# A change to a kernel

A Trainium2 kernel in raw Bass for eight cores. Each change is traced through the code before it is run; then its result is given, and at the end why.

## The inputs

From the reference program:

~~~python
D_MODEL = 1024
BATCH = 4
SEQ = 4096
DEPTH = 1
DEC_BATCH = 16
DEC_SEQ = 16
PAST_LEN = 4096
CHUNK = 64
D_MIX = D_MODEL
D_POOL = D_MIX // 2
D_CONV = D_MIX - D_POOL
POOL_WINDOWS = (2, 4, 8, 16)
N_POOL_GROUPS = len(POOL_WINDOWS)
POOL_GROUP = D_POOL // N_POOL_GROUPS
POOL_HIST = max(POOL_WINDOWS) - 1
CONV_WIDTH = 31
CONV_HIST = CONV_WIDTH - 1
D_IN = 2 * D_POOL + 3 * D_CONV
RMS_EPS = 1e-6
LN_EPS = 1e-5
kernel_name = "hymba_pool_conformer_stream"
def setup_inputs(seed: int = 0) -> dict:
    key = jax.random.key(seed)
    ks = jax.random.split(key, 16)
    f32 = jnp.float32
    nrm = lambda k, s: jax.random.normal(k, s, f32)
    return {
        'x_prompt': nrm(ks[0], (BATCH, SEQ, D_MODEL)),
        'x_sample': nrm(ks[1], (DEC_BATCH, DEC_SEQ, D_MODEL)),
        'cache_pool': nrm(ks[2], (DEPTH, DEC_BATCH, POOL_HIST, D_POOL)),
        'cache_conv': 0.5 * nrm(ks[3], (DEPTH, DEC_BATCH, CONV_HIST, D_CONV)),
        'norm_g': 1.0 + 0.05 * nrm(ks[4], (DEPTH, D_MODEL)),
        'w_in': nrm(ks[5], (DEPTH, D_MODEL, D_IN)) * D_MODEL ** -0.5,
        'pool_mix': nrm(ks[6], (DEPTH, N_POOL_GROUPS, POOL_GROUP, POOL_GROUP)) * POOL_GROUP ** -0.5,
        'pool_scale': 1.0 + 0.1 * nrm(ks[7], (DEPTH, D_POOL)),
        'dw_w': nrm(ks[8], (DEPTH, CONV_WIDTH, D_CONV)) * CONV_WIDTH ** -0.5,
        'dw_b': 0.02 * nrm(ks[9], (DEPTH, D_CONV)),
        'ln_g': 1.0 + 0.05 * nrm(ks[10], (DEPTH, D_CONV)),
        'ln_b': 0.02 * nrm(ks[11], (DEPTH, D_CONV)),
        'pw_w': nrm(ks[12], (DEPTH, D_CONV, D_CONV)) * D_CONV ** -0.5,
        'pw_b': 0.02 * nrm(ks[13], (DEPTH, D_CONV)),
        'w_out': nrm(ks[14], (DEPTH, D_MIX, D_MODEL)) * D_MIX ** -0.5,
        'final_g': 1.0 + 0.05 * nrm(ks[15], (D_MODEL,)),
    }
~~~

## The kernel

This version passes the check below. Parts that the changes do not touch are left out, as marked.

~~~python
import functools
from contextlib import ExitStack
import numpy as np
import concourse.bass as bass
import concourse.mybir as mybir
from concourse.bass_utils import run_bass_kernel_spmd
F32 = mybir.dt.float32
BF16 = mybir.dt.bfloat16
ALU = mybir.AluOpType
AF = mybir.ActivationFunctionType
class Sched:
    def __init__(self, nc):
# ... lines 13 to 20 left out
    def op(self, eng, fn, reads=(), writes=(), dma=None, batch=None):
# ... lines 22 to 38 left out
        if dma is not None and dma in self.last_dma and not same_batch:
            deps.add(self.last_dma[dma])
        deps.discard(idx)
        self.ops.append(dict(eng=eng, fn=fn, deps=deps, dma=dma, batch=batch))
# ... lines 43 to 53 left out
    def emit(self, stack):
# ... lines 55 to 59 left out
        cnt = {}
# ... lines 61 to 67 left out
        for i, o in enumerate(ops):
# ... lines 69 to 80 left out
            for sd, d in need.items():
                key = (o['eng'], sd)
                if waited.get(key, 0) < pos[d]:
                    waited[key] = pos[d]
                    w.append(d)
# ... lines 86 to 98 left out
        for st in cnt:
            nm = ('d_' + st[1]) if isinstance(st, tuple) else ('e_' + st)
            sems[st] = stack.enter_context(nc.semaphore(nm))
        nwait = 0
        for i, o in enumerate(ops):
            e = engs[o['eng']]
# ... lines 105 to 120 left out
NPH = 16
NQ = 4
TAU = 128
VT = 130
UT = 129
WINS = (2, 4, 8, 16)
NTAP = 31
NG = 64
GCH = 8
NCHUNK = 8
# ... lines 131 to 136 stand in the diff
        return nc.dram_tensor(name, list(shape), F32, kind="ExternalInput").ap()
    def dout(name, shape):
        return nc.dram_tensor(name, list(shape), F32, kind="ExternalOutput").ap()
    xp_d = din("xp", (2048, 1024))
    xh_d = din("xh", (64, 1024))
    cpool_d = din("cpool", (30, 512))
    cconv_d = din("cconv", (60, 512))
    win_d = din("w_in", (128, 20, 8, 128))
    wout_d = din("w_out", (128, 8, 1024))
    pww_d = din("pw_w", (128, 4, 512))
    pmw_d = din("pool_mix", (128, 4, 128))
    fg_d = din("final_g", (1, 1024))
    ng_d = din("norm_g", (1, 1024))
    rows_d = din("rows", (3, 512))
    wt_d = din("wtab", (128, NCHUNK, 384))
    pp_d = din("pp", (128, NPP))
# ... lines 153 to 155 left out
    sp_pool_d = dout("sp_pool", (15, 512))
    sp_conv_d = dout("sp_conv", (30, 512))
    ss_pool_d = dout("ss_pool", (30, 512))
    ss_conv_d = dout("ss_conv", (60, 512))
# ... lines 160 to 162 left out
    with ExitStack() as st:
        def at(off, name, shape, dt):
            n = 1
            for s_ in shape[1:]:
                n *= s_
            n *= 2 if dt == BF16 else 4
            off = (off + 31) // 32 * 32
            assert base + off + n <= top, (name, base + off + n, top)
            return nc.alloc_sbuf_tensor_at(name, list(shape), dt, offset=base + off), off + n
        o = 0
        HT, o = at(o, "HT", (128, NQ, 8, 512), BF16)
        z_win = o
        WIN, o = at(o, "WIN", (128, 20, 1024), BF16)
        WOUT, z = at(z_win, "WOUT", (128, 8, 1024), BF16)
        PWW, z = at(z, "PWW", (128, 4, 512), BF16)
# ... lines 178 to 185 left out
        z_u = o
        U, o = at(o, "U", (128, 4, NPH, UT), F32)
        CO, z = at(z_u, "CO", (128, NPH, 512), F32)
        assert z <= o
        z_a = o
        XA = []
        for k in range(4):
# ... lines 193 to 204 stand in the diff
        z_p = z
        PA, z = at(z, "PA", (128, NPH, UT), F32)
        PB, z = at(z, "PB", (128, NPH, UT), F32)
        o = max(o, z)
        SGC = [None, None]
        SGC[0], z = at(z_p, "SGC0", (128, 4, 512), F32)
        SGC[1], z = at(z, "SGC1", (128, 4, 512), F32)
        assert z <= o
        z_v = o
        VST = [None, None]
# ... lines 215 to 227 left out
        LT = [None, None, None]
        LT[0], z = at(z, "LT0", (128, 512), F32)
        LT[1], z = at(z, "LT1", (128, 512), F32)
        LT[2], z = at(z, "LT2", (128, 512), F32)
        assert z <= o
        z_w = o
        WT = [None, None, None]
# ... lines 235 to 242 stand in the diff
            XR[k], z = at(z, "XR%d" % k, (128, 1024), F32)
        LNO, z = at(z, "LNO", (128, 4, 512), BF16)
        o = max(o, z)
        GB, o = at(o, "GB", (128, 1024), F32)
        LNG, z = at(o - 4096, "LNG", (128, 512), F32)
        LNB, z = at(z, "LNB", (128, 512), F32)
        z_f = o
        STA, o = at(o, "STA", (64, 512), F32)
        STB, o = at(o, "STB", (64, 512), F32)
        FGB, z = at(z_f, "FGB", (128, 1024), F32)
        ID32, o = at(o, "ID32", (128, 128), F32)
        IDB, o = at(o, "IDB", (128, 128), BF16)
        PP, o = at(o, "PP", (128, NPP), F32)
        o = (o + 31) // 32 * 32
        NEGH, o = at(o, "NEGH", (128, 4), F32)
        STAT, o = at(o, "STAT", (128, 72), F32)
        BNS, o = at(o, "BNS", (128, 17, 6), F32)
        MV, o = at(o, "MV", (128, 17, 2), F32)
        RLN, o = at(o, "RLN", (128, 17), F32)
        o = (o + 31) // 32 * 32
        IOT, o = at(o, "IOT", (128, 16), F32)
        CNT, o = at(o, "CNT", (128, 16), F32)
        INV, o = at(o, "INV", (128, 4, 16), F32)
        T16, o = at(o, "T16", (128, 16), F32)
# ... lines 267 to 300 stand in the diff
            i = cnt['ps'] % 8
            cnt['ps'] += 1
            return i, 'PS%d' % i
        def r3(ap, a):
            return ap.rearrange("p (a b) -> p a b", a=a)
        def load(dst, src, key, chan, eng='sp', extra=()):
            S.op(eng, lambda e: e.dma_start(out=dst, in_=src), writes=[key] + list(extra), dma=chan)
        def act(out, in_, func, reads, writes, **kw):
            S.op('act', lambda e: e.activation(out=out, in_=in_, func=func, **kw), reads=reads, writes=writes)
        def tt(out, a, b, op, reads, writes, eng='dve'):
            S.op(eng, lambda e: e.tensor_tensor(out=out, in0=a, in1=b, op=op), reads=reads, writes=writes)
        def ts(out, a, s1, op0, reads, writes, s2=None, op1=None, eng='dve'):
            if op1 is None:
                S.op(eng, lambda e: e.tensor_scalar(out=out, in0=a, scalar1=s1, scalar2=None, op0=op0),
                     reads=reads, writes=writes)
            else:
                S.op(eng, lambda e: e.tensor_scalar(out=out, in0=a, scalar1=s1, scalar2=s2, op0=op0, op1=op1),
                     reads=reads, writes=writes)
        def stt(out, a, s, b, op0, op1, reads, writes):
            S.op('dve', lambda e: e.scalar_tensor_tensor(out=out, in0=a, scalar=s, in1=b, op0=op0, op1=op1),
                 reads=reads, writes=writes)
        def mm(out, lhsT, rhs, start, stop, reads, writes):
            S.op('pe', lambda e: e.matmul(out, lhsT=lhsT, rhs=rhs, start=start, stop=stop),
                 reads=reads, writes=writes)
        def tr(out, in_, ident, reads, writes):
            S.op('pe', lambda e: e.transpose(out=out, in_=in_, identity=ident), reads=reads, writes=writes)
        MU, MVB, MVA, MGP, MGC = 8, 0, 4, 12, 16
        wkey = {}
        def load_win(lo, hi, chan):
            for m in range(lo, hi):
                wkey[m] = 'WIN%d' % lo
            S.op('pool', lambda e: e.dma_start(out=WIN[:, lo:hi, :],
                                               in_=win_d[:, lo:hi].rearrange("p m k c -> p m (k c)")),
                 writes=['WIN%d' % lo], dma=chan)
        def wk(m, k):
# ... lines 336 to 343 stand in the diff
            return STAT[:, c:c + 1], 'ST%d' % c
        def rms(i, xt, xk, a, npart, junk, junkk):
            ss, ssk = stat(i, a)
            rs, rsk = stat(i, a + 1)
            S.op('act', lambda e: e.activation(out=junk, in_=xt, func=AF.Square, scale=1.0 / 32.0,
                                               accum_out=ss[0:npart, :]),
                 reads=[xk, 'STAT'], writes=[ssk, junkk])
            ts(ss[0:npart, :], ss[0:npart, :], EPS_RMS, ALU.add, [ssk], [ssk])
            tt(rs[0:npart, :], ss[0:npart, :], NEGH[0:npart, 0:1], ALU.pow, [ssk, 'NEGH', 'STAT'], [rsk], eng='pool')
            return rs, rsk
# ... lines 354 to 364 stand in the diff
            n = 64 if p == 'h' else 128
            h = hg_of[p]
            b, bk = psum()
            for k in range(8):
                tr(PSH[b][:, k * n:(k + 1) * n], HG[h][0:n, k * 128:(k + 1) * 128], IDB[0:n, 0:n],
                   ['HG%d' % h, 'IDB'], [bk])
            if p == 'h':
                act(HTH[:], r3(PSH[b][:, 0:512], 8), AF.Copy, [bk], ['HTH'])
            else:
                q, pq = p // 4, p % 4
                act(HT[:, q, :, pq * 128:(pq + 1) * 128], r3(PSH[b], 8), AF.Copy, [bk], ['HT%d' % p])
        def proj(q, m):
            b, bk = psum()
            if q == 'h':
                n = 64 if m < 12 else 32
                for k in range(8):
                    mm(PSB_[b][:, 0:n], wk(m, k), HTH[:, k, 0:n], k == 0, k == 7, [wkey[m], 'HTH'], [bk])
            else:
                hk = ['HT%d' % (4 * q + j) for j in range(4)]
                for k in range(8):
                    mm(PSB_[b][:], wk(m, k), HT[:, q, k, :], k == 0, k == 7, [wkey[m]] + hk, [bk])
            return PSB_[b], bk
        def u_unit(q, c):
            acc, bk = proj(q, MU + c)
            if q == 'h':
                act(US[:, c, :, 16:32], r3(acc[:, 0:32], 2), AF.Copy, [bk], ['USn%d' % c])
                act(U[:, c, :, 0:1], acc[:, 32:64].rearrange("p (a b) -> p a b", b=2)[:, :, 1:2], AF.Copy,
# ... lines 392 to 397 stand in the diff
                act(THH[:, c, :], acc[:, 0:64], AF.Tanh, [bk], ['THH%d' % c], scale=0.5)
                acc2, bk2 = proj(q, MVA + c)
                stt(VS32[:, c, :, 32:48], r3(THH[:, c, 0:32], 2), 1.0, r3(acc2[:, 0:32], 2), ALU.add, ALU.mult,
                    [bk2, 'THH%d' % c], ['VSn%d' % c])
                stt(VH[:, c, :, :], THH[:, c, 32:64].rearrange("p (a b) -> p a b", b=2), 1.0,
                    acc2[:, 32:64].rearrange("p (a b) -> p a b", b=2), ALU.add, ALU.mult,
                    [bk2, 'THH%d' % c], ['VH%d' % c])
                return
            t = cnt['th'] % 2
            cnt['th'] += 1
            act(TH[t][:], acc[:], AF.Tanh, [bk], ['TH%d' % t], scale=0.5)
            acc2, bk2 = proj(q, MVA + c)
            s = q % 2
            th3, ac3 = r3(TH[t][:], 4), r3(acc2[:], 4)
            stt(VST[s][:, c, :, 2:VT], th3, 1.0, ac3, ALU.add, ALU.mult, [bk2, 'TH%d' % t], ['VST%dc%d' % (s, c)])
            v32 = V32T[:, c, :].rearrange("p (t a) -> p a t", t=2)[:, 4 * q:4 * q + 4, :]
            stt(v32, th3[:, :, 126:128], 1.0, ac3[:, :, 126:128], ALU.add, ALU.mult,
                [bk2, 'TH%d' % t], ['V32T%d_%d' % (q, c)])
        def v_halo(q):
            s = q % 2
            S.op('pool', lambda e: e.tensor_copy(out=VST[s][:, :, :, 0:2], in_=VH[:, :, 4 * q:4 * q + 4, :]),
                 reads=['VH%d' % c for c in range(4)], writes=['VST%dh' % s])
        def v_shuffle(q):
            s = q % 2
            S.op('sp', lambda e: e.dma_start(
                out=vd_d[q].rearrange("(c p) x -> p c x", p=128), in_=VST[s][:].rearrange("p c a x -> p c (a x)")),
                reads=['VST%dc%d' % (s, c) for c in range(4)] + ['VST%dh' % s], writes=['VD%d' % q], dma='vw%d' % s)
            S.op('sp', lambda e: e.dma_start(
                out=VS[32 * q:32 * q + 32, :, :],
                in_=vd_d[q].rearrange("(g j) (a x) -> (j a) g x", j=8, a=4)),
                reads=['VD%d' % q], writes=['VS%d' % q], dma='vr%d' % s)
        def add(out, a, b, rd, wr):
            tt(out, a, b, ALU.add, rd, wr)
        def pool_init():
            for t, k in ((PA, 'PA'), (PB, 'PB')):
                S.op('dve', lambda e, t=t: e.memset(t[:, :, 0:1], 0.0), writes=[k])
        def pool_group(c):
            uk = ['U%dq%d' % (c, q) for q in range(4)] + ['U%dh' % c]
            u3 = U[:, c]
# ... lines 437 to 440 left out
            def level(dst, dk, src, sk, k):
                add(dst[:, k:16, :], src[:, k:16, :], src[:, 0:16 - k, :], sk, [dk])
                add(dst[:, 0:k, 1:UT], src[:, 0:k, 1:UT], src[:, 16 - k:16, 0:TAU], sk, [dk])
            def last(src, sk):
                stt(PL[:, c, :, :], src[:, :, 1:UT], 1.0 / WINS[c], u3[:, :, 1:UT], ALU.mult, ALU.subtract,
                    sk + uk, ['PL%d' % c])
                tt(T16[:], src[:, :, 1:2].rearrange("p a b -> p (a b)"), INV[:, c, :], ALU.mult,
                   sk + ['INV%d' % c], ['T16'])
                tt(PL[:, c, :, 0:1].rearrange("p a b -> p (a b)"), T16[:],
                   u3[:, :, 1:2].rearrange("p a b -> p (a b)"), ALU.subtract, ['T16'] + uk, ['PL%d' % c])
            n = 0
            while k < WINS[c]:
                dst, dk = bufs[n % 2]
                n += 1
                items.append(functools.partial(level, dst, dk, src, sk, k))
                src, sk = dst, [dk]
                k *= 2
            items.append(functools.partial(last, src, sk))
            return items
        def pool_sample():
            for m, w in enumerate(WINS):
# ... lines 462 to 464 left out
                bufs = [(PSA, 'PSA'), (PSB, 'PSB')]
# ... lines 466 to 476 left out
                stt(r3(PLS[:, m, :], 2), src[:, :, 16:32], 1.0 / w, us[:, :, 16:32], ALU.mult, ALU.subtract,
                    sk + uk, ['PLS%d' % m])
        def gp_unit(q, c):
            acc, bk = proj(q, MGP + c)
            b, pk = psum()
            if q == 'h':
                act(SGPH[:, c, :], acc[:, 0:32], AF.Silu, [bk], ['SGPH%d' % c])
                mm(PSB_[b][:, 0:32], PMW[:, c, :], PLS[:, c, :], True, True, ['PMW', 'PLS%d' % c], [pk])
                stt(MIXPH[:, c, :], PSB_[b][:, 0:32], PP[:, c:c + 1], SGPH[:, c, :], ALU.mult, ALU.mult,
                    [pk, 'PP', 'SGPH%d' % c], ['MIXPH%d' % c])
                return
            s = cnt['sgp'] % 3
            cnt['sgp'] += 1
            act(SGP[s][:], acc[:], AF.Silu, [bk], ['SGP%d' % s])
            plq = PL[:, c, 4 * q:4 * q + 4, :].rearrange("p a b -> p (a b)")
            mm(PSB_[b][:], PMW[:, c, :], plq, True, True, ['PMW', 'PL%d' % c], [pk])
            stt(plq, PSB_[b][:], PP[:, c:c + 1], SGP[s][:], ALU.mult, ALU.mult,
                [pk, 'PP', 'SGP%d' % s], ['MIXP%d_%d' % (q, c)])
# ... lines 495 to 512 stand in the diff
            for hf in range(2):
                b, bk = psum()
                for gl in range(4):
                    g = ch * 8 + hf * 4 + gl
                    for bb in range(3):
                        mm(PSB_[b][:, gl * 128:(gl + 1) * 128], VS[:, g, 2 - bb:2 - bb + 128],
                           WT[s][:, (hf * 4 + gl) * 3 + bb, :], bb == 0, bb == 2,
                           vsk + ['WT%d_%d' % (s, j) for j in range(8)], [bk])
                c0 = (ch * 8 + hf * 4) * 8
                tt(CO[:, :, c0:c0 + 32].rearrange("p t (g j) -> p t g j", j=8),
                   PSB_[b][:].rearrange("p (g t j) -> p t g j", g=4, j=8),
                   DWB[:, c0:c0 + 32].rearrange("p (g j) -> p g j", j=8).unsqueeze(1).to_broadcast([128, 16, 4, 8]),
                   ALU.add, [bk, 'DWB'], ['CO%d_%d' % (ch, hf)])
        cok = ['CO%d_%d' % (ch, hf) for ch in range(8) for hf in range(2)]
        def conv_sample():
            for c in range(4):
                dw = PP[:, 21 + 31 * c:21 + 31 * c + 31]
                for s in range(2):
                    row = VS32[:, c, s, 2:33]
                    win = bass.AP(row.tensor, row.offset, [list(row.ap[0]), [1, 16], [1, NTAP]])
                    tt(PRODS[:, s], win, dw.unsqueeze(1).to_broadcast([128, 16, NTAP]), ALU.mult,
                       ['VSn%d' % c, 'VSh%d' % c, 'PP'], ['PRS'])
                S.op('dve', lambda e, c=c: e.tensor_reduce(
                    out=COS[:, c, :], in_=PRODS[:].rearrange("p s t k -> p (s t) k"),
                    axis=mybir.AxisListType.X, op=ALU.add),
                    reads=['PRS'], writes=['CS%d' % c])
                ts(COS[:, c, :], COS[:, c, :], 0.5, ALU.mult, ['CS%d' % c, 'PP'], ['CS%d' % c],
                   s2=PP[:, 4 + c:5 + c], op1=ALU.add)
        def ln_stats(q):
            for p in range(4 * q, 4 * q + 4):
                S.op('dve', lambda e, p=p: e.bn_stats(out=BNS[:, p, :], in_=CO[:, p, :]),
                     reads=cok, writes=['BNS%d' % p])
            for p in range(4 * q, 4 * q + 4):
                S.op('dve', lambda e, p=p: e.bn_aggr(out=MV[:, p, :], in_=BNS[:, p, :]),
                     reads=['BNS%d' % p], writes=['MV%d' % q])
            ln_rs(MV[:, 4 * q:4 * q + 4, 1:2].rearrange("p a b -> p (a b)"), RLN[:, 4 * q:4 * q + 4], 'MV%d' % q,
                  'RLN%d' % q, 128, 4)
        def ln_rs(var, rs, mk, rk, n, w):
            ts(rs, var, EPS_LN, ALU.add, [mk], [rk])
            tt(rs, rs, NEGH[0:n, 0:w], ALU.pow, [rk, 'NEGH'], [rk], eng='pool')
        def ln_apply_p(q, pq):
            p = 4 * q + pq
            ln_tile(CO[:, p, :], MV[:, p, 0:1], RLN[:, p:p + 1], 128, LNO[:, pq, :], 'LNO%d' % pq,
                    cok + ['MV%d' % q], 'RLN%d' % q)
        def ln_apply(q):
            for pq in range(4):
                ln_apply_p(q, pq)
        def ln_h():
            b, bk = psum()
            for c in range(4):
                tr(PSB_[b][0:32, c * 128:(c + 1) * 128], COS[:, c, :], ID32[:], ['CS%d' % c, 'ID32'], [bk])
            S.op('dve', lambda e: e.bn_stats(out=BNS[0:32, 16, :], in_=PSB_[b][0:32, :]), reads=[bk], writes=['BNS16'])
            S.op('dve', lambda e: e.bn_aggr(out=MV[0:32, 16, :], in_=BNS[0:32, 16, :]), reads=['BNS16'],
                 writes=['MVh'])
            ln_rs(MV[0:32, 16, 1:2], RLN[0:32, 16:17], 'MVh', 'RLNh', 32, 1)
            ln_tile(PSB_[b][0:32, :], MV[0:32, 16, 0:1], RLN[0:32, 16:17], 32, LNOH[:], 'LNOH', [bk, 'MVh'], 'RLNh')
        def lno_trans_h():
            b, bk = psum()
            for c in range(4):
                tr(PSH[b][:, c * 32:(c + 1) * 32], LNOH[:, c * 128:(c + 1) * 128], IDB[0:32, 0:32],
                   ['LNOH', 'IDB'], [bk])
            act(LNOTH[:].rearrange("p a b -> p (a b)"), PSH[b][:, 0:128], AF.Copy, [bk], ['THLNO'])
# ... lines 575 to 581 left out
        def lno_trans(q):
            for cc in range(2):
                b, bk = psum()
                for c in range(2):
                    for pq in range(4):
                        tr(PSH[b][:, c * 512 + pq * 128:c * 512 + pq * 128 + 128],
                           LNO[:, pq, (cc * 2 + c) * 128:(cc * 2 + c + 1) * 128], IDB[:],
                           ['LNO%d' % pq, 'IDB'], [bk])
                act(LNOT[:, cc * 2:cc * 2 + 2, :].rearrange("p a b -> p (a b)"), PSH[b], AF.Copy, [bk],
                    ['LNOT%d' % cc])
        def pw(q):
            s = q if q == 'h' else q % 2
            n = 32 if q == 'h' else 512
            src = LNOTH if q == 'h' else LNOT
            for m in range(4):
                b, bk = psum()
                for c in range(4):
                    mm(PSB_[b][:, 0:n], PWW[:, c, m * 128:(m + 1) * 128], src[:, c, 0:n], c == 0, c == 3,
                       ['PWW', 'THLNO' if q == 'h' else 'LNOT%d' % (c // 2)], [bk])
                dst = MIXCH[:, m, :] if q == 'h' else MIXC[s][:, m, :]
                sg = SGCH[:, m, :] if q == 'h' else SGC[s][:, m, :]
                stt(dst, PSB_[b][:, 0:n], PP[:, 8 + m:9 + m], sg, ALU.add, ALU.mult,
                    [bk, 'PP', ('SGCH_%d' % m if q == 'h' else 'SGC%s_%d' % (s, m))], [('MIXCH_%d' % m if q == 'h' else 'MIXC%s_%d' % (s, m))] )
        def gc_unit(q, m):
            acc, bk = proj(q, MGC + m)
            if q == 'h':
                act(SGCH[:, m, :], acc[:, 0:32], AF.Silu, [bk], ['SGCH_%d' % m])
            else:
                act(SGC[q % 2][:, m, :], acc[:], AF.Silu, [bk], ['SGC%d_%d' % (q % 2, m)])
        def load_xr(p):
            s = p % 4
            load(XR[s][:], xt_d[p], 'XR%d' % s, 'xr%d' % s, 'sp')
        def out_mm(p, nh):
            b, bk = psum()
            n = 32 if p == 'h' else 128
            for e_ in range(8):
# ... lines 618 to 620 left out
                else:
                    q, pq = p // 4, p % 4
# ... lines 623 to 627 left out
            xr, xk = (XH[0:32, :], 'XH') if p == 'h' else (XR[p % 4][:], 'XR%d' % (p % 4))
            tt(xr[:, nh * 512:(nh + 1) * 512], PSB_[b][0:n, :], xr[:, nh * 512:(nh + 1) * 512], ALU.add,
               [bk, xk], [xk])
        def fin(p):
            n = 32 if p == 'h' else 128
            i = 16 if p == 'h' else p
            xr, xk = (XH[0:32, :], 'XH') if p == 'h' else (XR[p % 4][:], 'XR%d' % (p % 4))
            return rms(i, xr, xk, 2, n, JUNKB[0:n, :], 'JUNKB')
        def fin2(p, rs, rsk):
            n = 32 if p == 'h' else 128
            xr, xk = (XH[0:32, :], 'XH') if p == 'h' else (XR[p % 4][:], 'XR%d' % (p % 4))
            stt(xr, xr, rs[0:n, :], FGB[0:n, :], ALU.mult, ALU.mult, [xk, rsk, 'FGB'], [xk])
            if p == 'h':
                S.op('sp', lambda e: e.dma_start(out=ys_d, in_=xr), reads=[xk], writes=['o_ys'], dma='st_s')
            else:
                S.op('sp', lambda e: e.dma_start(
                    out=yp_d.rearrange("(t p) d -> p t d", p=NPH)[p], in_=xr),
                    reads=[xk], writes=['o_yp%d' % p], dma='st%d' % (p % 4))
        def state_rows(src, nrows, scale, dst, stg, stgk, reads, okey, chan):
            b, bk = psum()
            for c in range(4):
                tr(PSB_[b][0:nrows, c * 128:(c + 1) * 128], src(c), ID32[:], reads(c) + ['ID32'], [bk])
            act(stg[0:nrows, :], PSB_[b][0:nrows, :], AF.Copy, [bk], [stgk], scale=scale)
            S.op('sp', lambda e: e.dma_start(out=dst, in_=stg[0:nrows, :]), reads=[stgk], writes=[okey], dma=chan)
        def state_out(kind):
            if kind == 'ss_pool':
# ... lines 654 to 657 left out
            elif kind == 'ss_conv':
# ... lines 659 to 662 left out
            elif kind == 'sp_pool':
                state_rows(lambda c: U[:, c, 1:16, TAU:UT].rearrange("p a b -> p (a b)"), 15, 1.0, sp_pool_d,
                           STA, 'STA', lambda c: ['U%dq%d' % (c, q) for q in range(4)], 'o_spp', 'st_a')
            else:
                state_rows(lambda c: V32T[:, c, 2:32], 30, 0.5, sp_conv_d, STB, 'STB',
                           lambda c: ['V32T%d_%d' % (q, c) for q in range(4)], 'o_spc', 'st_b')
        def cache_prep():
            for m in range(4):
                b, bk = psum()
                tr(PSB_[b][:, 0:30], STA[0:30, m * 128:(m + 1) * 128], ID32[0:30, 0:30], ['STA', 'ID32'], [bk])
                act(US[:, m, :, 1:16], r3(PSB_[b][:, 0:30], 2), AF.Copy, [bk], ['USh%d' % m])
            for c in range(4):
                b, bk = psum()
                tr(PSB_[b][:, 0:60], STB[0:60, c * 128:(c + 1) * 128], ID32[0:60, 0:60], ['STB', 'ID32'], [bk])
# ... lines 677 to 779 stand in the diff
            for _ in range(n):
# ... lines 781 to 864 stand in the diff
        info = S.emit(st)
        info['sbuf'] = base + o_end
        info['top'] = top
    return nc, info
_CACHE = {}
def _get_program():
# ... lines 871 to 873 left out
def _pack_pp(inp, pos0):
# ... lines 875 to 884 left out
    pp[:, 21:145] = dw.T.reshape(4, 128, NTAP).transpose(1, 0, 2).reshape(128, 4 * NTAP)
    return pp
def _wtab(dw):
    w = np.zeros((512, 96), np.float32)
    w[:, 32:32 + NTAP] = np.asarray(dw, np.float32).T
# ... lines 890 to 894 left out
    p = np.arange(NPH)
    k = 30 + s[:, None, None] - p[None, None, :] - 16 * b[None, :, None]
    ch = 8 * g[None, :] + j[:, None]
    t = w[ch[:, :, None, None], 32 + k[:, None, :, :]]
    return np.ascontiguousarray(t.reshape(128, NCHUNK, 384))
def kernel(**inputs):
# ... lines 901 to 938 left out
    sp_pool = np.empty((1, 4, 15, 512), np.float32)
    sp_conv = np.empty((1, 4, 30, 512), np.float32)
    ss_pool = np.empty((1, 16, 15, 512), np.float32)
    ss_conv = np.empty((1, 16, 30, 512), np.float32)
# ... lines 943 to 952 left out
~~~

## The check

Each version is built for the chip and then run in the instruction-level simulator with its race detector on. The run must end, and the outputs must be finite and agree with the reference within bounds. A version can fail by a data race, a semaphore race, a deadlock, NaN or inf, wrong values, a read of memory that it has not written, or a refusal by the build. The simulator fills memory that was never written with NaN and refuses most reads of bytes that still belong to an earlier tile.

## Change 1, to the kernel above

~~~diff
--- before.py
+++ after.py
@@ -131,6 +131,8 @@
 EPS_RMS = 1e-6
 EPS_LN = 1e-5
 NPP = 145
+NHG = 4
+NXA = 8
 def build_program():
     nc = bass.Bass("TRN2", target_bir_lowering=False)
     def din(name, shape):
@@ -193,12 +195,10 @@
             t, o = at(o, "XA%d" % k, (128, 1024), F32)
             XA.append(t)
         HG = []
-        for k in range(3):
+        for k in range(NHG):
             t, o = at(o, "HG%d" % k, (128, 1024), BF16)
             HG.append(t)
-        JUNKA, o = at(o, "JUNKA", (128, 1024), BF16)
         THH, o = at(o, "THH", (128, 4, 64), F32)
-        PRODS, o = at(o, "PRODS", (128, 2, 16, NTAP), F32)
         PSA, o = at(o, "PSA", (128, 2, 32), F32)
         PSB, o = at(o, "PSB", (128, 2, 32), F32)
         PL, z = at(z_a, "PL", (128, 4, NPH, TAU), BF16)
@@ -235,8 +235,12 @@
         for k in range(3):
             WT[k], o = at(o, "WT%d" % k, (128, 24, 128), BF16)
         WTAB = [None, None]
-        WTAB[0], o = at(o, "WTAB0", (128, 24, 16), BF16)
-        WTAB[1], o = at(o, "WTAB1", (128, 24, 16), BF16)
+        WTAB[0], o = at(o, "WTAB0", (128, 24, 16), F32)
+        WTAB[1], o = at(o, "WTAB1", (128, 24, 16), F32)
+        z = z_w
+        for k in range(4, NXA):
+            t, z = at(z, "XA%d" % k, (128, 1024), F32)
+            XA.append(t)
         XR = [None] * 4
         z = z_w
         for k in range(4):
@@ -267,34 +271,40 @@
         V32T, o = at(o, "V32T", (128, 4, 32), F32)
         VH, o = at(o, "VH", (128, 4, 16, 2), BF16)
         XH, o = at(o, "XH", (64, 1024), F32)
+        ONE, o = at(o, "ONE", (1, 128), F32)
         HTH, o = at(o, "HTH", (128, 8, 64), BF16)
         US, o = at(o, "US", (128, 4, 2, 32), F32)
         VS32, o = at(o, "VS32", (128, 4, 2, 48), F32)
         PLS, o = at(o, "PLS", (128, 4, 32), BF16)
         PMW, o = at(o, "PMW", (128, 4, 128), BF16)
-        SGPH, o = at(o, "SGPH", (128, 4, 32), F32)
-        SGCH, o = at(o, "SGCH", (128, 4, 32), F32)
-        COS, o = at(o, "COS", (128, 4, 32), F32)
-        MIXPH, o = at(o, "MIXPH", (128, 4, 32), BF16)
-        MIXCH, o = at(o, "MIXCH", (128, 4, 32), BF16)
-        LNOTH, o = at(o, "LNOTH", (128, 4, 32), BF16)
+        z = 2048
+        SGPH, z = at(z, "SGPH", (128, 4, 32), F32)
+        SGCH, z = at(z, "SGCH", (128, 4, 32), F32)
+        COS, z = at(z, "COS", (128, 4, 32), F32)
+        MIXPH, z = at(z, "MIXPH", (128, 4, 32), BF16)
+        MIXCH, z = at(z, "MIXCH", (128, 4, 32), BF16)
+        LNOTH, z = at(z, "LNOTH", (128, 4, 32), BF16)
+        PRODS, z = at(8192, "PRODS", (128, 2, 16, NTAP), F32)
         o_end = o
         PSB_ = [st.enter_context(nc.psum_tensor("PS%d" % s, [128, 512], F32)) for s in range(8)]
         PSH = [p.bitcast(BF16)[:] for p in PSB_]
         S = Sched(nc)
-        k_win = ['WIN%d' % m for m in (0, 2, 4, 6, 8, 10)]
+        k_win = ['WIN%d' % m for m in range(12)]
         k_u = ['U%dq%d' % (c, q) for c in range(4) for q in range(4)] + ['U%dh' % c for c in range(4)]
-        k_a = ['XA0', 'XA1', 'XA2', 'XA3', 'HG0', 'HG1', 'HG2', 'JUNKA', 'PRS', 'PSA', 'PSB'] + \
+        k_a = ['XA%d' % k for k in range(NXA)] + ['HG%d' % k for k in range(NHG)] + ['PSA', 'PSB'] + \
             ['THH%d' % c for c in range(4)]
         k_v = ['VST%dc%d' % (s, c) for s in range(2) for c in range(4)] + ['VST0h', 'VST1h', 'TH0', 'TH1']
         k_w = ['WT%d_%d' % (s, j) for s in range(3) for j in range(8)] + ['WTAB0', 'WTAB1']
+        k_h0 = ['HT%d' % p for p in range(4)]
         for new, olds in (
                 ('WOUT', k_win), ('PWW', k_win), ('DWB', k_win),
                 ('MIXC', ['VS%d' % q for q in range(4)]), ('CO', k_u),
                 ('PL', k_a), ('PA', k_a), ('PB', k_a), ('SGC', ['PA', 'PB']),
                 ('SGP', k_v), ('LT', k_v), ('LNO', k_v + ['SGP0', 'SGP1', 'SGP2'] + k_w), ('XR', k_w),
+                ('WT', ['XA%d' % k for k in range(4, NXA)]),
                 ('LNG', ['GB']), ('LNB', ['GB']), ('FGB', ['STA', 'STB']),
-                ('JUNKB', ['HT%d' % p for p in range(4)])):
+                ('JUNKB', k_h0), ('SGPH', k_h0), ('SGCH', k_h0), ('CS', k_h0), ('MIXPH', k_h0),
+                ('MIXCH', k_h0), ('THLNO', k_h0), ('PRS', ['HT%d' % p for p in range(4, 8)])):
             S.over.append((new, olds))
         cnt = dict(ps=0, hg=0, th=0, sgp=0, lt=0)
         def psum():
@@ -336,8 +346,14 @@
             return WIN[:, m, k * 128:(k + 1) * 128]
         xt_d = xp_d.rearrange("(t p) d -> p t d", p=NPH)
         def load_x(p, eng='sp'):
-            s = p % 4
+            s = p % NXA
             load(XA[s][:], xt_d[p], 'XA%d' % s, 'xa%d' % s, eng)
+        def gain():
+            S.op('dve', lambda e: e.memset(ONE[:], 1.0), writes=['ONE'])
+            for hf in range(2):
+                b, bk = psum()
+                mm(PSB_[b][:], ONE[:], XH[0:1, hf * 512:(hf + 1) * 512], True, True, ['ONE', 'GROW'], [bk])
+                act(GB[:, hf * 512:(hf + 1) * 512], PSB_[b][:], AF.Copy, [bk], ['GB'])
         hg_of = {}
         def stat(i, kind):
             c = i * 4 + kind
@@ -354,11 +370,11 @@
         def pre(p):
             n = 64 if p == 'h' else 128
             i = 16 if p == 'h' else p
-            xt = XH[0:64, :] if p == 'h' else XA[p % 4][:]
-            xk = 'XH' if p == 'h' else 'XA%d' % (p % 4)
-            rs, rsk = rms(i, xt, xk, 0, n, JUNKA[0:n, :], 'JUNKA')
-            h = cnt['hg'] % 3
+            xt = XH[0:64, :] if p == 'h' else XA[p % NXA][:]
+            xk = 'XH' if p == 'h' else 'XA%d' % (p % NXA)
+            h = cnt['hg'] % NHG
             cnt['hg'] += 1
+            rs, rsk = rms(i, xt, xk, 0, n, HG[h][0:n, :], 'HG%d' % h)
             hg_of[p] = h
             stt(HG[h][0:n, :], xt, rs[0:n, :], GB[0:n, :], ALU.mult, ALU.mult, [xk, rsk, 'GB'], ['HG%d' % h])
         def trans(p):
@@ -392,6 +408,17 @@
                     [bk], ['U%dh' % c])
             else:
                 act(U[:, c, 4 * q:4 * q + 4, 1:UT], r3(acc[:], 4), AF.Copy, [bk], ['U%dq%d' % (c, q)])
+        def u_first():
+            bs = [psum() for _ in range(4)]
+            def tile(j):
+                for c in range(4):
+                    for k in range(8):
+                        mm(PSB_[bs[c][0]][:, j * 128:(j + 1) * 128], wk(MU + c, k),
+                           HT[:, 0, k, j * 128:(j + 1) * 128], k == 0, k == 7, [wkey[MU + c], 'HT%d' % j], [bs[c][1]])
+            def out():
+                for c in range(4):
+                    act(U[:, c, 0:4, 1:UT], r3(PSB_[bs[c][0]][:], 4), AF.Copy, [bs[c][1]], ['U%dq0' % c])
+            return tile, out
         def v_unit(q, c):
             acc, bk = proj(q, MVB + c)
             if q == 'h':
@@ -495,18 +522,14 @@
         def load_wt(ch):
             S.op('pool', lambda e: e.dma_start(out=WTAB[ch % 2][:].rearrange("p a b -> p (a b)"), in_=wt_d[:, ch, :]),
                  writes=['WTAB%d' % (ch % 2)], dma='wtab%d' % (ch % 2))
-        def build_wt(ch, eng):
+        def build_wt(ch):
             s = ch % 3
-            if eng == 'pool':
-                for j in range(8):
-                    ts(WT[s][:].rearrange("p a (b j) -> p (a b) j", j=8)[:, :, j:j + 1].rearrange("p a b -> p (a b)"),
-                       WTAB[ch % 2][:].rearrange("p a b -> p (a b)"), PP[:, 13 + j:14 + j], ALU.mult,
-                       ['PP', 'WTAB%d' % (ch % 2)], ['WT%d_%d' % (s, j)], eng='pool')
-            else:
-                tt(WT[s][:].rearrange("p a (b j) -> p (a b) j", j=8),
-                   WTAB[ch % 2][:].rearrange("p a b -> p (a b)").unsqueeze(2).to_broadcast([128, 384, 8]),
-                   PP[:, 13:21].unsqueeze(1).to_broadcast([128, 384, 8]), ALU.mult,
-                   ['PP', 'WTAB%d' % (ch % 2)], ['WT%d_%d' % (s, j) for j in range(8)])
+            for j in range(8):
+                act(WT[s][:].rearrange("p a (b j) -> p (a b) j", j=8)[:, :, j:j + 1].rearrange("p a b -> p (a b)"),
+                    WTAB[ch % 2][:].rearrange("p a b -> p (a b)"), AF.Copy, ['PP', 'WTAB%d' % (ch % 2)],
+                    ['WT%d_%d' % (s, j)], scale=PP[:, 13 + j:14 + j])
+            if ch + 2 < NCHUNK:
+                load_wt(ch + 2)
         vsk = ['VS%d' % q for q in range(4)]
         def conv_chunk(ch):
             s = ch % 3
@@ -677,103 +700,99 @@
                 act(VS32[:, c, :, 2:32], r3(PSB_[b][:, 0:60], 2), AF.Copy, [bk],
                     ['VSh%d' % c], scale=2.0)
         JUNKB = at(0, "JUNKB", (128, 1024), BF16)[0]
-        load_win(8, 10, 'w0')
-        load_win(10, 12, 'w1')
-        load_win(0, 2, 'w2')
-        load_win(4, 6, 'w3')
-        load_win(2, 4, 'w4')
-        load_win(6, 8, 'w5')
+        S.op('pool', lambda e: e.memset(NEGH[:], -0.5), writes=['NEGH'])
+        S.op('pool', lambda e: e.memset(STAT[:], 0.0), writes=['STAT'])
+        for m in (8, 9, 10, 11):
+            load_win(m, m + 1, 'w%d' % (m % 4))
+        for m in (0, 4, 1, 5, 2, 6, 3, 7):
+            load_win(m, m + 1, 'w%d' % m)
         load(ID32[:], id_d, 'ID32', 'c_id')
+        load(XH[0:1, :], ng_d, 'GROW', 'c_gb')
         load_x(0)
-        load(XH[:], xh_d, 'XH', 'c_xh', 'act')
         load_x(1, 'act')
-        load(GB[:], ng_d.partition_broadcast(128), 'GB', 'c_gb')
-        load(PP[:], pp_d, 'PP', 'c_pp')
         load_x(2)
         load_x(3, 'act')
+        S.op('sp', lambda e: e.dma_start(out=PP[:], in_=pp_d), writes=['PP'], dma='c_pp')
+        load_x(4)
+        load_x(5, 'act')
+        S.op('dve', lambda e: e.tensor_copy(out=IDB[:], in_=ID32[:]), reads=['ID32'], writes=['IDB'])
+        gain()
+        load(XH[:], xh_d, 'XH', 'c_xh', 'sp', ['GROW'])
+        load_x(6)
+        load_x(7, 'act')
         load(STA[0:30, :], cpool_d, 'STA', 'c_sta')
         load(STB[0:60, :], cconv_d, 'STB', 'c_stb')
-        S.op('pool', lambda e: e.memset(NEGH[:], -0.5), writes=['NEGH'])
-        S.op('pool', lambda e: e.memset(STAT[:], 0.0), writes=['STAT'])
         S.op('pool', lambda e: e.iota(IOT[:], [[1, 16]], base=0, channel_multiplier=0,
                                       allow_small_or_imprecise_dtypes=True), writes=['IOT'])
-        S.op('pool', lambda e: e.dma_start(out=PMW[:], in_=pmw_d), writes=['PMW'], dma='w6')
-        load_wt(0)
-        load_wt(1)
-        S.op('dve', lambda e: e.tensor_copy(out=IDB[:], in_=ID32[:]), reads=['ID32'], writes=['IDB'])
-        pre('h')
+        S.op('pool', lambda e: e.dma_start(out=PMW[:], in_=pmw_d), writes=['PMW'], dma='w8')
+        load_win(12, 16, 'w9')
+        load_win(16, 20, 'w10')
+        utile, uout = u_first()
         pre(0)
+        trans(0)
         pre(1)
-        trans('h')
-        trans(0)
+        utile(0)
         trans(1)
         pre(2)
+        utile(1)
+        trans(2)
         pre(3)
-        trans(2)
+        utile(2)
         trans(3)
-        for p in range(4, 8):
+        utile(3)
+        uout()
+        for p in range(8, 12):
             load_x(p)
+        pre('h')
+        pre(4)
+        trans('h')
+        v_unit(0, 0)
+        pre(5)
+        for c in range(4):
+            u_unit('h', c)
+        trans(4)
+        v_unit('h', 0)
+        v_unit(0, 1)
+        pre(6)
+        trans(5)
+        v_unit('h', 1)
+        v_unit(0, 2)
+        pre(7)
+        trans(6)
+        v_unit('h', 2)
+        v_unit(0, 3)
+        trans(7)
+        v_unit('h', 3)
+        v_halo(0)
+        v_shuffle(0)
+        for p in range(12, 16):
+            load_x(p)
+        for c in range(4):
+            u_unit(1, c)
+            pre(8 + c)
+            if c >= 1:
+                trans(8 + c - 1)
+        cache_prep()
+        trans(11)
+        pool_sample()
         ts(CNT[:], IOT[:], PP[:, 12:13], ALU.add, ['IOT', 'PP'], ['CNT'], s2=1.0, op1=ALU.add)
         for m, w in enumerate(WINS):
             ts(INV[:, m, :], CNT[:], float(w), ALU.min, ['CNT'], ['INV%d' % m])
             S.op('dve', lambda e, m=m: e.reciprocal(out=INV[:, m, :], in_=INV[:, m, :]),
                  reads=['INV%d' % m], writes=['INV%d' % m])
         for c in range(4):
-            u_unit('h', c)
-            u_unit(0, c)
-        cache_prep()
-        for j in range(4, 6):
-            pre(j)
-        v_unit('h', 0)
-        v_unit(0, 0)
-        trans(4)
-        pre(6)
-        v_unit('h', 2)
-        v_unit('h', 1)
-        v_unit(0, 1)
-        trans(5)
-        pre(7)
-        for p in range(8, 12):
-            load_x(p)
-        v_unit('h', 3)
-        v_halo(0)
-        trans(6)
-        v_unit(0, 2)
-        trans(7)
-        v_unit(0, 3)
-        v_shuffle(0)
-        pool_sample()
-        for c in range(4):
-            u_unit(1, c)
-            pre(8 + c)
-            if c >= 1:
-                trans(8 + c - 1)
-        load_win(12, 16, 'w2')
-        load_win(16, 20, 'w3')
-        build_wt(0, 'pool')
-        v_halo(1)
-        for p in range(12, 16):
-            load_x(p)
-        conv_sample()
-        v_unit(1, 0)
-        trans(11)
-        v_unit(1, 1)
-        for c in range(4):
             u_unit(2, c)
             pre(12 + c)
             if c >= 1:
                 trans(12 + c - 1)
-        v_unit(1, 2)
+        v_halo(1)
+        v_unit(1, 0)
         trans(15)
-        v_unit(1, 3)
-        v_shuffle(1)
+        v_unit(1, 1)
         for c in (3, 2, 1, 0):
             u_unit(3, c)
-        load(LNG[:], rows_d[0:1, :].partition_broadcast(128), 'LNG', 'c_gb')
-        load(LNB[:], rows_d[1:2, :].partition_broadcast(128), 'LNB', 'c_pp')
-        state_out('ss_pool')
-        state_out('ss_conv')
-        state_out('sp_pool')
+        load_wt(0)
+        load_wt(1)
         pool_init()
         pg = iter([x for c in (3, 2, 1, 0) for x in pool_group(c)])
         def pooling(n):
@@ -781,84 +800,104 @@
                 f = next(pg, None)
                 if f is not None:
                     f()
+        v_unit(1, 2)
+        pooling(1)
+        v_unit(1, 3)
+        v_shuffle(1)
+        pooling(1)
+        load(LNG[:], rows_d[0:1, :].partition_broadcast(128), 'LNG', 'c_gb')
+        load(LNB[:], rows_d[1:2, :].partition_broadcast(128), 'LNB', 'c_pp')
         v_halo(2)
-        build_wt(1, 'pool')
-        load_wt(2)
         for c in range(4):
             v_unit(2, c)
-            pooling(2)
+            if c in (0, 2):
+                build_wt(c // 2)
+            pooling(1)
         v_shuffle(2)
         v_halo(3)
-        build_wt(2, 'pool')
-        load_wt(3)
+        state_out('ss_pool')
         for c in range(4):
             v_unit(3, c)
-            pooling(2)
+            if c == 0:
+                build_wt(2)
+            pooling(1)
         v_shuffle(3)
-        state_out('sp_conv')
         load(DWB[:], rows_d[2:3, :].partition_broadcast(128), 'DWB', 'c_sta')
-        load(FGB[:], fg_d.partition_broadcast(128), 'FGB', 'c_stb')
-        S.op('pool', lambda e: e.dma_start(out=PWW[:], in_=pww_d), writes=['PWW'], dma='w6')
+        S.op('pool', lambda e: e.dma_start(out=PWW[:], in_=pww_d), writes=['PWW'], dma='w8')
         S.op('pool', lambda e: e.dma_start(out=WOUT[:], in_=wout_d), writes=['WOUT'], dma='w4')
-        for c in (3, 2, 1, 0):
-            gp_unit(0, c)
-            pooling(2)
-        for c in range(4):
-            gp_unit('h', c)
+        for q in range(4):
+            gp_unit(q, 3)
+            pooling(1)
+        state_out('ss_conv')
+        state_out('sp_pool')
+        for q in range(4):
+            gp_unit(q, 2)
+            pooling(1)
+        pooling(20)
         ch = 0
-        for q in (1, 2):
-            for c in range(4):
+        for c in (1, 0):
+            for q in range(4):
                 conv_chunk(ch)
                 if ch + 3 < NCHUNK:
-                    build_wt(ch + 3, 'dve' if ch % 2 == 0 else 'pool')
-                    if ch + 4 < NCHUNK:
-                        load_wt(ch + 4)
+                    build_wt(ch + 3)
                 ch += 1
                 gp_unit(q, c)
+        state_out('sp_conv')
+        load(FGB[:], fg_d.partition_broadcast(128), 'FGB', 'c_stb')
         for p in range(4):
             load_xr(p)
         ln_stats(0)
+        for m in range(4):
+            gc_unit(0, m)
+        ln_apply(0)
         for c in range(4):
-            gp_unit(3, c)
-        ln_apply(0)
-        ln_h()
+            gp_unit('h', c)
+            gc_unit('h', c)
+        ln_stats(1)
         for m in range(4):
-            gc_unit('h', m)
-            gc_unit(0, m)
+            gc_unit(1, m)
         lno_trans(0)
-        lno_trans_h()
-        ln_stats(1)
-        pw('h')
         pw(0)
+        ln_apply_p(1, 0)
+        ln_apply_p(1, 1)
+        conv_sample()
         pend = None
+        def fin_pend():
+            fin2(*pend)
+            if pend[0] != 'h' and pend[0] + 4 < NPH:
+                load_xr(pend[0] + 4)
         for q in range(4):
-            if q < 3:
-                for m in range(4):
-                    gc_unit(q + 1, m)
             for pq in range(4):
                 p = 4 * q + pq
                 out_mm(p, 0)
                 if pend is not None:
-                    fin2(*pend)
-                    if pend[0] != 'h' and pend[0] + 4 < NPH:
-                        load_xr(pend[0] + 4)
+                    fin_pend()
                 out_mm(p, 1)
                 pend = (p,) + fin(p)
-                if q < 3:
-                    ln_apply_p(q + 1, pq)
-                    if pq == 3:
-                        lno_trans(q + 1)
-                        if q < 2:
-                            ln_stats(q + 2)
-            if q == 0:
+                if q < 2:
+                    gc_unit(q + 2, pq)
+                if pq == 2 and q < 3:
+                    lno_trans(q + 1)
+                if q < 3 and pq < 2:
+                    ln_apply_p(q + 1, pq + 2)
+                if q < 2 and pq == 1:
+                    ln_stats(q + 2)
+                if q < 2 and pq >= 2:
+                    ln_apply_p(q + 2, pq - 2)
+                if q == 0 and pq == 2:
+                    ln_h()
+                if q == 0 and pq == 3:
+                    lno_trans_h()
+                if q == 1 and pq == 0:
+                    pw('h')
+            if q == 1:
                 out_mm('h', 0)
-                fin2(*pend)
-                load_xr(pend[0] + 4)
+                fin_pend()
                 out_mm('h', 1)
                 pend = ('h',) + fin('h')
             if q < 3:
                 pw(q + 1)
-        fin2(*pend)
+        fin_pend()
         outs = ['o_ys', 'o_ssp0', 'o_ssp1', 'o_ssc0', 'o_ssc1', 'o_spp', 'o_spc']
         outs += ['o_yp%d' % p for p in range(NPH)]
         S.op('sp', None, reads=outs)
~~~

### Trace

1. The hunks in order.
- `NHG = 4`, `NXA = 8`: constants.
- `HG` grows to four slots. `JUNKA` goes, and `PRODS` leaves this region.
- `WTAB` becomes F32. `XA4..7` are placed at `z_w`, over `WT`.
- `ONE` is added. `SGPH..LNOTH` move to bytes 2048 and up, and `PRODS` to 8192, both inside `HT`.
- `k_win`, `k_a`, `k_h0` and the `S.over` entries are rewritten.
- `load_x` uses `p % NXA`; `gain()` builds `GB` through PE and PSUM.
- `pre` uses `HG[h]` as the junk output.
- `u_first` holds four PSUM banks over four tiles.
- `build_wt` moves to ACT and itself calls `load_wt(ch + 2)`.
- The main order is rewritten: loads, units, pooling, conv, LN and output loop.

2. Space. `WT` is 3 × 6144 = 18432 bytes and `WTAB` 2 × 1536, so the area ends at `z_w`+21504; it ended at 20480 (`XR` 16384 plus `LNO` 4096). That is +1024. `ONE` adds 512, and the six moved tiles give back 512·3 + 256·3 = 2304. The tail shrinks by 768. At `z_a`, `PL`+`PA`+`PB` = 32896 still exceeds the XA/HG side (16384+8192+1024+512 = 26112). It fits.

3. `XA4..7` cover `z_w`+0..16384, which is all `WT` and no `WTAB` (from 18432). Can a `WT` write hit a live `XA`? The first `build_wt(0)` stands after `pre(15)`, and `('WT', ['XA%d' ...])` names those keys. `XR` lies on the same bytes and waits on `k_w`, whose `WT` ops already follow the XA reads. Even if the `WT` prefix is first met by `WTAB0`, `load_wt(0)` also follows `pre(15)`. Closed.

4. XA rotation. `load_x(8..11)` reuse slots 0..3 after `pre(0..3)`. `load_x(12..15)` reuse 4..7 after `pre(7)`. Each channel `xa0..xa7` is serialised by `deps.add(self.last_dma[dma])`, also where the queue changes from act to sp.

5. HG rotation. The slots are 0,1,2,3 for tiles 0..3, `h`=0, 4=1, 5=2, 6=3, 7=0, 8=1, ..., 11=0, 12=1, 15=0. Is every slot transposed before reuse? `trans('h')` is before `pre(7)`, `trans(4)` before `pre(8)`, `trans(7)` before `pre(11)`, `trans(8)` before `pre(12)`, and `trans(11)` before `pre(15)`. The junk Square writes key `HG%d`, so it waits for the PE reads, and the following `stt` writes the same key and orders behind it. Closed.

6. `gain()`: `load(XH[0:1, :], ng_d, 'GROW', 'c_gb')` writes the row and the memset writes `ONE`. The matmul has K=1, M=128, N=512, fp32 on both sides, 2048 bytes = one bank. ACT copies it to `GB`. The full `XH` load has `['GROW']` among its writes, so it waits for both matmuls. `pre('h')` reads `XH` only later. All 64 rows are loaded.

7. `u_first`. `gain` took banks 0 and 1, `bs` is 2,3,4,5; `trans(0..3)` take 6,7,0,1. The next `psum()`, in `trans('h')`, gives 2, after `uout()`. Does `start` on columns of tile 1 spoil tile 0? The Trainium skill (PSUM) says `first_mm` clears bits over the bank, not data. In bank 2, tile 0's group has reached k=7 before tile 1 starts and never accumulates again. No two groups are open at once. `utile(j)` reads `HT%d` of j only, written by the `trans(j)` before it. All 512 columns of each bank are written before `uout` reads.

8. WIN keys. Single loads give `WIN0..WIN11`; `wkey` matches and `k_win` lists all twelve. WOUT (16384) and PWW (4096) lie in the first 24576 bytes. Both are loaded after `v_unit(3,3)`, the last use of m<12. `w0..w3` are reused, serialised by channel. WIN12 and WIN16 are loaded early into their own bytes.

9. HT overlays. The moved tiles run 2048..4352, inside q=0 (0..8192); `PRODS` runs 8192..12160, inside q=1. The last read of HT q=0 is `gc_unit(0, m)`, before `gp_unit('h', c)`. The last read of q=1 is `gc_unit(1, m)`, before `conv_sample()`. Could `SGPH0` match the `SGP` entry first and lose `k_h0`, as the matching lines are left out? Its ACT write reads the PSUM of `proj('h', ..)`, issued on PE after the q=0 matmuls. The skill (TensorE) says MATMULs complete in program order, so the PSUM dependency covers it. The same holds for `SGCH` and `MIXCH`. `MIXPH`, `CS`, `THLNO` and `PRS` have their own entries. JUNKB stays in 0..2048.

10. `build_wt` on ACT: input F32 [128,384], output strided bf16 in SBUF, scale a [128,1] fp32 column. The skill (ScalarE) allows a per-partition scale pointer. Whether the builder limits it for Copy is not printed; no printed line forbids it. The eight j columns fill `WT`. Chunks: loads 0,1; builds 0,1,2 load 2,3,4; builds 3,4,5 load 5,6,7; builds 6,7 load none. Slot `ch % 2` always holds the chunk built. `build_wt(ch + 3)` follows `conv_chunk(ch)` on slot `ch % 3`. `WTAB` is F32 from F32 DRAM, so no cast.

11. Pooling. The window doubling gives 5+4+3+2 = 14 items if `k` starts at 1. Calls before `gp_unit(0, 3)`: 1+1+4+4 = 10, beyond the 5 of c=3 and the 9 needed for c=2. The four `pooling(1)` calls beside `gp_unit(q, 3)` end the rest before c=1,0 and before `CO` overlays `U`. `state_out('sp_pool')` also reads U before that. `INV` is written before `pool_group`; the printed `pool_sample` lines use `1.0 / w`.

12. Shuffles and halos. `v_halo(0)` follows all four `v_unit('h', c)`. `v_halo(2)` rewrites `VST0h` after `v_shuffle(0)`, and `v_halo(3)` comes after `v_shuffle(1)`; keys hold the DMA reads.

13. LN ring. Before the loop: q=0 applied, transposed, `pw(0)`, then tiles (1,0),(1,1). Loop q=0: pq0 (1,2); pq1 (1,3), `ln_stats(2)`; pq2 `lno_trans(1)` and only then (2,0); pq3 (2,1); end `pw(1)`. q=1 repeats with stats(3); q=2 finishes (3,2),(3,3), `lno_trans(3)`, `pw(3)`. LNOT is rewritten only after the previous `pw`. SGC: `gc_unit(q + 2)` refills slot q%2 after `pw(q)`. LNO overlaps WT2 and WTAB, covered by `k_w`.

14. The h path: `conv_sample`, `ln_h` (q0,pq2), `lno_trans_h` (pq3), `pw('h')` (q1,pq0), `out_mm('h')` after q=1. `fin_pend` only reads the outer `pend`, so it sees the current tuple. `load_xr(p+4)` comes at tile p+1, and for p=7 beside `out_mm('h')`, always before `out_mm(p+4, 0)`. Each of the sixteen outputs is stored once. FGB loads after the last state output on STA/STB.

15. Weighing. No fault was met. The riskiest new accesses are the small sample tiles inside HT, closed by the last `gc_unit(0, m)` reads preceding them, and the held banks of `u_first`, closed by 4+4 distinct banks up to `uout()`. The residual doubt is the Copy activation with a pointer scale and the left-out matching of `S.over`. The forecast is a pass.

Verdict before the run: it passes the check (chance of passing: 88 in 100).

### Result

The version passed the check. It also gave the right result on a Trainium2 chip.

## Why change 1 passed

A near version read memory that it had not written, or went out of bounds:

~~~text
RuntimeError: Attempt to read data for sbuf tensor PLS_120 (id: 83) accessed memory that's uninitialized
~~~

From that version to this one:

~~~diff
--- before.py
+++ after.py
@@ -723,6 +723,4 @@
         load(STA[0:30, :], cpool_d, 'STA', 'c_sta')
         load(STB[0:60, :], cconv_d, 'STB', 'c_stb')
-        for p in range(8, 12):
-            load_x(p)
         S.op('pool', lambda e: e.iota(IOT[:], [[1, 16]], base=0, channel_multiplier=0,
                                       allow_small_or_imprecise_dtypes=True), writes=['IOT'])
@@ -744,4 +742,6 @@
         utile(3)
         uout()
+        for p in range(8, 12):
+            load_x(p)
         pre('h')
         pre(4)
@@ -775,4 +775,5 @@
         cache_prep()
         trans(11)
+        pool_sample()
         ts(CNT[:], IOT[:], PP[:, 12:13], ALU.add, ['IOT', 'PP'], ['CNT'], s2=1.0, op1=ALU.add)
         for m, w in enumerate(WINS):
~~~

The change removes `pool_sample()` from after `v_shuffle(0)` and puts it back after `trans(11)`, so a value with one producer is moved. `PLS` gets its bytes from the printed `stt(r3(PLS[:, m, :], 2), ...)` in `pool_sample`. The read comes much later, in `gp_unit('h', c)`: `mm(PSB_[b][:, 0:32], PMW[:, c, :], PLS[:, c, :], ...)`.

The new call stands after both printed producers of its input `US`: `u_unit('h', c)` writes columns 16:32 and `cache_prep()` writes columns 1:16. It also stands before every `gp_unit('h', c)`. The four passes over `WINS` fill `PLS` 0 to 3, the four slices that the matmuls read.

The near version differs in two places. One bears on `PLS`: `pool_sample()` after `trans(11)` is absent. The other is the place of `load_x(8..11)`, which stood before `pre(0)`. With `s = p % NXA` those loads refill `XA0..3` before `pre(0..3)` read them, so by the code tiles 0 to 3 would have been given the rows of tiles 8 to 11. The message does not report that second fault, and it cannot leave `PLS` unwritten. The function is defined but not called, so nothing writes `PLS`, and the message names "sbuf tensor PLS_120". The reader is likely the matmul in `gp_unit('h', c)`, since the message names no instruction. The read still lists `'PLS%d' % c`, but naming a key writes no bytes. The deciding rule, that unwritten memory may as a rule not be read, comes from the check and the message. The near version on a chip: not run.

The trace in hindsight. The forecast was right. Steps 3 to 9 and 13 close the real risks of shared bytes, rotation and held banks, and the trace's recounted numbers stand: 21504, 2304, 4352, 12160, 32896, 14 items. The gap is the writer of `PLS`: step 11 touches `pool_sample` only for "`1.0 / w`", and step 14 follows the h path without it. Steps 9, 11 and 12 leaned on left-out lines: the `S.over` matching, the start of `k`, and how keys record reads. The result settles the Copy activation with a pointer scale, accepted by build, simulator and chip. It shows no race from the `S.over` matching in this order, but not how the matching works.

To carry over. When a change rewrites a long main sequence of calls, list each removed call and find where it returns. For each one, check that the buffer it alone fills is written after its inputs and before its first reader.
